# Final output staging widened to four slots at another address, and the Vector engine's second-half FFN split loop interleaved with gating of the saved left half

A Trainium2 kernel in raw Bass, reviewed for correctness before it was run.

## The reference

~~~python
import math
import jax, jax.numpy as jnp
from jax import lax
import numpy as np
D_MODEL = 1024
BATCH = 1
SEQ = 1024
DEPTH = 1
HEAD_DIM = 64
BLOCK = 128
WINDOW = 128
A_Q_HEADS = 8
A_KV_HEADS = 2
A_GROUP = A_Q_HEADS // A_KV_HEADS
B_HEADS = 8
N_BRANCHES = 2
ROPE_THETA = 10000.0
RMS_EPS = 1e-6
_ffn_raw = (8 * D_MODEL + 2) // 3
D_FF = ((_ffn_raw + 255) // 256) * 256
A_Q_W = A_Q_HEADS * HEAD_DIM
A_KV_W = A_KV_HEADS * HEAD_DIM
B_W = B_HEADS * HEAD_DIM
GATE_W = N_BRANCHES * D_MODEL
IN_SPLITS = [A_Q_W, A_KV_W, A_KV_W, B_W, B_W, B_W, B_HEADS, GATE_W]
IN_OFFSETS = list(np.cumsum(IN_SPLITS)[:-1])
IN_W = int(sum(IN_SPLITS))
N_ADA = 6
kernel_name = "hybrid_swa_sink_fox_gated_block"
def rms_norm(x, g):
    xf = x.astype(jnp.float32)
    y = xf * lax.rsqrt(jnp.mean(xf * xf, axis=-1, keepdims=True) + RMS_EPS)
    return (y * g.astype(jnp.float32)).astype(x.dtype)
def rope(x, positions):
    dh = x.shape[-1]
    inv_freq = 1.0 / (ROPE_THETA ** (jnp.arange(0, dh, 2, dtype=jnp.float32) / dh))
    ang = positions.astype(jnp.float32)[..., None] * inv_freq
    cos = jnp.cos(ang)[:, :, None, :]
    sin = jnp.sin(ang)[:, :, None, :]
    xf = x.astype(jnp.float32)
    x1, x2 = xf[..., : dh // 2], xf[..., dh // 2:]
    out = jnp.concatenate([x1 * cos - x2 * sin, x2 * cos + x1 * sin], axis=-1)
    return out.astype(x.dtype)
def sliding_window_gqa_sinks(q, k, v, sinks):
    B, S, _, dh = q.shape
    nb = S // BLOCK
    scale = 1.0 / math.sqrt(dh)
    qb = q.reshape(B, nb, BLOCK, A_KV_HEADS, A_GROUP, dh)
    pad = ((0, 0), (BLOCK, 0), (0, 0), (0, 0))
    kp = jnp.pad(k, pad).reshape(B, nb + 1, BLOCK, A_KV_HEADS, dh)
    vp = jnp.pad(v, pad).reshape(B, nb + 1, BLOCK, A_KV_HEADS, dh)
    kb = jnp.concatenate([kp[:, :-1], kp[:, 1:]], axis=2)
    vb = jnp.concatenate([vp[:, :-1], vp[:, 1:]], axis=2)
    s = jnp.einsum('bnqhgd,bnkhd->bnhgqk', qb, kb).astype(jnp.float32) * scale
    q_loc = jnp.arange(BLOCK) + BLOCK
    k_loc = jnp.arange(2 * BLOCK)
    rel = q_loc[:, None] - k_loc[None, :]
    band = (rel >= 0) & (rel < WINDOW)
    k_abs = jnp.arange(nb)[:, None] * BLOCK + k_loc[None, :] - BLOCK
    valid = band[None, :, :] & (k_abs >= 0)[:, None, :]
    s = jnp.where(valid[None, :, None, None], s, -jnp.inf)
    sink = sinks.astype(jnp.float32).reshape(1, 1, A_KV_HEADS, A_GROUP, 1, 1)
    m = jnp.maximum(jnp.max(s, axis=-1, keepdims=True), sink)
    p = jnp.exp(s - m)
    denom = jnp.sum(p, axis=-1, keepdims=True) + jnp.exp(sink - m)
    p = p / denom
    o = jnp.einsum('bnhgqk,bnkhd->bnqhgd', p, vb.astype(jnp.float32))
    return o.reshape(B, S, A_Q_HEADS * dh)
def forgetting_attention(q, k, v, log_f):
    B, S, H, dh = q.shape
    nb = S // BLOCK
    scale = 1.0 / math.sqrt(dh)
    cum = lax.cumsum(log_f, axis=1)
    cum_k = jnp.transpose(cum, (0, 2, 1))
    k_pos = jnp.arange(S)
    vf = v.astype(jnp.float32)
    def one_block(i):
        start = i * BLOCK
        qi = lax.dynamic_slice_in_dim(q, start, BLOCK, axis=1)
        ci = lax.dynamic_slice_in_dim(cum, start, BLOCK, axis=1)
        s = jnp.einsum('bqhd,bkhd->bhqk', qi, k).astype(jnp.float32) * scale
        s = s + jnp.transpose(ci, (0, 2, 1))[..., None] - cum_k[:, :, None, :]
        q_pos = start + jnp.arange(BLOCK)
        s = jnp.where((k_pos[None, :] <= q_pos[:, None])[None, None], s, -jnp.inf)
        p = jax.nn.softmax(s, axis=-1)
        return jnp.einsum('bhqk,bkhd->bqhd', p, vf)
    o = lax.map(one_block, jnp.arange(nb))
    return jnp.transpose(o, (1, 0, 2, 3, 4)).reshape(B, S, H * dh)
def setup_inputs(seed: int = 0) -> dict:
    key = jax.random.key(seed)
    ks = jax.random.split(key, 20)
    f32 = jnp.float32
    nrm = lambda k, shape, s: jax.random.normal(k, shape, f32) * s
    x = nrm(ks[0], (BATCH, SEQ, D_MODEL), 1.0)
    c = nrm(ks[1], (BATCH, D_MODEL), 1.0)
    positions = jnp.broadcast_to(jnp.arange(SEQ, dtype=jnp.int32), (BATCH, SEQ))
    w_ada = nrm(ks[2], (DEPTH, D_MODEL, N_ADA * D_MODEL), 0.5 * D_MODEL ** -0.5)
    b_ada = nrm(ks[3], (DEPTH, N_ADA * D_MODEL), 0.01)
    g_pre_mix = 1.0 + nrm(ks[4], (DEPTH, D_MODEL), 0.05)
    g_post_mix = 1.0 + nrm(ks[5], (DEPTH, D_MODEL), 0.05)
    w_in = nrm(ks[6], (DEPTH, D_MODEL, IN_W), D_MODEL ** -0.5)
    b_f = 1.0 + nrm(ks[7], (DEPTH, B_HEADS), 0.1)
    sinks = nrm(ks[8], (DEPTH, A_Q_HEADS), 0.5)
    w_branch_a = nrm(ks[9], (DEPTH, A_Q_W, D_MODEL), A_Q_W ** -0.5)
    w_branch_b = nrm(ks[10], (DEPTH, B_W, D_MODEL), B_W ** -0.5)
    w_out = nrm(ks[11], (DEPTH, D_MODEL, D_MODEL), D_MODEL ** -0.5)
    g_pre_ffn = 1.0 + nrm(ks[12], (DEPTH, D_MODEL), 0.05)
    g_post_ffn = 1.0 + nrm(ks[13], (DEPTH, D_MODEL), 0.05)
    w_ffn_in = nrm(ks[14], (DEPTH, D_MODEL, 2 * D_FF), D_MODEL ** -0.5)
    w_ffn_out = nrm(ks[15], (DEPTH, D_FF, D_MODEL), D_FF ** -0.5)
    return {"x": x, "c": c, "positions": positions, "w_ada": w_ada, "b_ada": b_ada,
            "g_pre_mix": g_pre_mix, "g_post_mix": g_post_mix, "w_in": w_in, "b_f": b_f,
            "sinks": sinks, "w_branch_a": w_branch_a, "w_branch_b": w_branch_b,
            "w_out": w_out, "g_pre_ffn": g_pre_ffn, "g_post_ffn": g_post_ffn,
            "w_ffn_in": w_ffn_in, "w_ffn_out": w_ffn_out}
def reference(x, c, positions, w_ada, b_ada, g_pre_mix, g_post_mix, w_in, b_f, sinks,
              w_branch_a, w_branch_b, w_out, g_pre_ffn, g_post_ffn, w_ffn_in, w_ffn_out):
    B, S, D = x.shape
    for l in range(DEPTH):
        ada = (c @ w_ada[l] + b_ada[l]).reshape(B, N_ADA, D)[:, :, None, :]
        shift_m, scale_m, gate_m = ada[:, 0], ada[:, 1], ada[:, 2]
        shift_f, scale_f, gate_f = ada[:, 3], ada[:, 4], ada[:, 5]
        h = rms_norm(x, g_pre_mix[l]) * (1.0 + scale_m) + shift_m
        proj = h @ w_in[l]
        qa, ka, va, qb, kb, vb, f_logit, gate_logit = jnp.split(proj, IN_OFFSETS, axis=-1)
        qa = rope(qa.reshape(B, S, A_Q_HEADS, HEAD_DIM), positions)
        ka = rope(ka.reshape(B, S, A_KV_HEADS, HEAD_DIM), positions)
        va = va.reshape(B, S, A_KV_HEADS, HEAD_DIM)
        o_a = sliding_window_gqa_sinks(qa, ka, va, sinks[l]).astype(x.dtype)
        log_f = jax.nn.log_sigmoid((f_logit + b_f[l]).astype(jnp.float32))
        o_b = forgetting_attention(qb.reshape(B, S, B_HEADS, HEAD_DIM),
                                   kb.reshape(B, S, B_HEADS, HEAD_DIM),
                                   vb.reshape(B, S, B_HEADS, HEAD_DIM), log_f).astype(x.dtype)
        gates = jax.nn.sigmoid(gate_logit).reshape(B, S, N_BRANCHES, D)
        merged = gates[:, :, 0] * (o_a @ w_branch_a[l]) + gates[:, :, 1] * (o_b @ w_branch_b[l])
        y = merged @ w_out[l]
        x = x + gate_m * rms_norm(y, g_post_mix[l])
        h = rms_norm(x, g_pre_ffn[l]) * (1.0 + scale_f) + shift_f
        gu = h @ w_ffn_in[l]
        g_part, u_part = gu[..., :D_FF], gu[..., D_FF:]
        y = (jax.nn.silu(g_part) * u_part) @ w_ffn_out[l]
        x = x + gate_f * rms_norm(y, g_post_ffn[l])
    return x
_drawn_inputs = setup_inputs
def setup_inputs(seed=0):
    import zlib
    import numpy as np
    out = dict(_drawn_inputs(seed))
    spreads = {}
    factors = {'b_ada': 3.299, 'b_f': 4.09, 'sinks': 8.0, 'g_post_ffn': 2.702}
    for name, (base, spread) in spreads.items():
        noise = np.random.default_rng([zlib.crc32(name.encode()), seed]).standard_normal(out[name].shape)
        drawn = base * np.exp(spread * noise) if base else spread * noise
        out[name] = __import__('jax').numpy.asarray(drawn.astype(out[name].dtype))
    for name, factor in factors.items():
        out[name] = (out[name] * factor).astype(out[name].dtype)
    return out
~~~

## The kernel before

This version passed the check below.

Parts that the change does not touch are left out, as marked.

~~~python
from contextlib import ExitStack
import math
import concourse.bass as bass
from concourse import mybir
F32 = mybir.dt.float32
F32R = mybir.dt.float32r
BF16 = mybir.dt.bfloat16
I32 = mybir.dt.int32
ALU = mybir.AluOpType
ACT = mybir.ActivationFunctionType
P = 128
HALF = 64
NT = 512
EPS = 1e-6
BIG = 3.0e38
MASKED = -1.0e30
ROUND = 1.5 * 2.0 ** 23
TURN = (6.28125, 0.0019350051879882812, 3.019813448190689e-07, 1.0253376273028358e-11)
PI_BELOW = 3.1415925
BR_BANK = (4, 5, 6, 3)
TERMS = ((0, 0), (0, 1), (1, 0))
def hybrid_layer(nc, x, c, positions, w_ada, b_ada, g_pre_mix, g_post_mix, w_in, b_f, sinks,
                 w_branch_a, w_branch_b, w_out, g_pre_ffn, g_post_ffn, w_ffn_in, w_ffn_out,
                 inv_freq, out):
    S, D = x.shape[1], x.shape[2]
    NTOK = S // P
    KD = D // P
    CH = S // NT
    FT = w_ffn_out.shape[1] // P
    DFF = FT * P
    HD = HALF
    A_Q, A_KV, B_H = sinks.shape[1], 2, b_f.shape[1]
    C_QA = 0
    C_KA = C_QA + A_Q * HD
    C_VA = C_KA + A_KV * HD
    C_QB = C_VA + A_KV * HD
    C_KB = C_QB + B_H * HD
    C_VB = C_KB + B_H * HD
    C_F = C_VB + B_H * HD
    C_G = C_F + B_H
    VB_W, VA_W = B_H * HD, A_KV * HD
    WV = VB_W + B_H + VA_W
    SM = 1.0 / math.sqrt(HD)
    assert (S, D, HD, VB_W, A_Q, B_H) == (1024, 1024, 64, 512, 8, 8)
    oT_dram = nc.dram_tensor("oT_dram", (8, P, S), F32, kind="Internal").ap()
    x1_dram = nc.dram_tensor("x1_dram", (NTOK, P, D), F32, kind="Internal").ap()
    ncum_dram = nc.dram_tensor("ncum_dram", (B_H, S), F32, kind="Internal").ap()
    base = (nc.sbuf_base + 63) // 64 * 64
    KB = 1024
# ... lines 50 to 87 left out
    P_END = (cursor[0] + 63) // 64 * 64
    H0 = P_END
    W0 = H0 + 64 * KB
    R0 = W0 + 24 * KB
    R_SIZE = nc.sbuf_usable_end - base - R0
    assert R_SIZE >= int(128.5 * KB), R_SIZE
    act_hl = [at(f"act_{s}", H0 + i * 32 * KB, [P, KD, S], F32R) for i, s in enumerate(("hi", "lo"))]
    wraw = at("wraw", W0, [P, 2, KD, P])
    w_hl = [at(f"w_{s}", W0 + (1 + i) * 8 * KB, [P, 2, KD, P], F32R) for i, s in enumerate(("hi", "lo"))]
    CS = 72 * KB + 8 * KD * WV
    wada = at("wada", R0, [P, 2, KD, NT])
# ... lines 99 to 102 left out
    wv_hl = [at(f"wv_{s}", R0 + 72 * KB + i * 4 * KD * WV, [P, KD, WV], F32R) for i, s in enumerate(("hi", "lo"))]
    wvraw = at("wvraw", W0, [P, KD, WV])
    xin = at("xin", R0 + 40 * KB, [P, NTOK, D])
    cs = at("cs", R0 + CS, [P, 2, 2, S])
    htmp = at("htmp", R0 + CS + 8 * KB, [P, 2, NT])
    junk = at("junk", R0 + CS + 12 * KB, [P, D])
    prow = at("prow", H0, [88, P])
    vb_hl = at("vb_hl", R0, [P, NTOK, B_H, 2, HD], F32R)
    va_hl = at("va_hl", R0 + 32 * KB, [P, NTOK, A_KV, 2, HD], F32R)
# ... lines 112 to 123 left out
    ob_hl = [at(f"ob_{s}", R0 + 32 * i * KB, [P, KD, S], F32R) for i, s in enumerate(("hi", "lo"))]
    merged = at("merged", R0 + 64 * KB, [P, KD, S])
    sg = at("sg", R0 + 96 * KB, [P, 4, NT])
    adaraw = at("adaraw", R0 + CS - 8 * KB, [P, 2, KD, P])
    ada_acc2 = at("ada_acc2", R0 + CS, [P, 4, P])
    grow = at("grow", R0 + CS, [P, 2, D])
    woraw = at("woraw", R0 + CS + 8 * KB, [P, 2, D])
    xr = at("xr", R0 + 64 * KB, [P, 2, D])
    x1 = at("x1", R0 + 72 * KB, [P, 2, D])
    xn = at("xn", R0 + 80 * KB, [P, 4, D])
    htmp2 = at("htmp2", R0 + 96 * KB, [P, 2, NT])
    junk2 = at("junk2", R0 + 100 * KB, [P, D])
    junk_x = at("junk_x", R0 + CS + 8 * KB, [P, D])
    diag = at("diag", R0 + 96 * KB, [P, 4, P])
    act_ff = at("act_ff", R0, [P, FT, S])
    sl = at("sl", R0 + CS - 8 * KB, [P, 4, NT])
    w2raw = at("w2raw", R0 + 88 * KB, [P, 2, NT])
    w2_hl = [at(f"w2_{s}", R0 + (92 + 4 * i) * KB, [P, 2, NT], F32R) for i, s in enumerate(("hi", "lo"))]
    ah_hl = [at(f"ah_{s}", H0 + 8 * i * KB, [P, 2, S], F32R) for i, s in enumerate(("hi", "lo"))]
    y0 = at("y0", H0 + 16 * KB, [P, NTOK, NT])
    x1r = at("x1r", H0 + 32 * KB, [P, 4, D])
    fin = at("fin", H0 + 48 * KB, [P, 2, D])
    junk3 = at("junk3", H0 + 56 * KB, [P, D])
    PAIRS = 8
    NU = PAIRS * NTOK * 2
    def parts(u):
        return u // 16, (u % 16) // 2, u % 2
    def width(u):
        p, i, _ = parts(u)
        return P * (min(i + 1, 2) if p < 4 else i + 1)
    def first_block(u):
        p, i, _ = parts(u)
        return max(i - 1, 0) if p < 4 else 0
    def scores_slot(u):
        return s_sb[:, u % 3] if u % 3 < 2 else s_sb2[:, :]
    def v_of(u, blk, lo):
        p, _, h = parts(u)
        v = va_hl[:, blk, h] if p < 4 else vb_hl[:, blk, 2 * (p - 4) + h]
        return v[:, 0] if lo else v.rearrange("p a d -> p (a d)")
    p_groups = {}
    o_group = {}
    group_kind = []
    np_groups = 0
# ... lines 167 to 178 left out
    CUM_STEP = 2
# ... lines 180 to 183 left out
    for p in range(PAIRS - 1):
        if p < 3:
            q_chunk[p + 1] = (len(chunks), len(chunks) + 1)
            for ch in range(CH):
                first, steps = 6 * ch, 6 + 4 * ch
                for s in range(steps):
                    mm_at[16 * p + first + s].append((len(chunks), 3 * KD * s // steps, 3 * KD * (s + 1) // steps))
                for part in range(4):
                    evac_at[16 * p + first + steps + part].append((len(chunks), part))
                chunk_bank.append(2 * ((len(chunks) + 1) % 2))
                chunks.append((p + 2, ch, q_hl, (p + 1) % 2, "rope"))
# ... lines 195 to 204 left out
    N_ROPE = 10
    N_ATT = 13
    N_BR = 3 * KD
    N_FF = N_ATT + N_BR
    N_ADA = 4 * KD
# ... lines 210 to 213 left out
    MIX_ORDER = [("residual", 0), ("residual", 1), ("norm", 0), ("residual", 2), ("norm", 1), ("norm", 2),
# ... lines 215 to 218 left out
    with ExitStack() as ctx:
        PS = ctx.enter_context(nc.psum_tensor("PS", [P, 8, NT], F32))
        def sem(name):
            return ctx.enter_context(nc.semaphore(name))
# ... lines 223 to 247 left out
        o_out = [sem(f"o_out{i}") for i in range(4)]
        dve_step, pool_step, act_step = sem("dve_step"), sem("pool_step"), sem("act_step")
        ob_in, ob_hi_ok, ob_split = sem("ob_in"), sem("ob_hi_ok"), sem("ob_split")
        g_ready, g_done = sem("g_ready"), sem("g_done")
        br_ready, br_taken, merged_ok = sem("br_ready"), sem("br_taken"), sem("merged_ok")
        wo_in = [sem("wo_in0"), sem("wo_in1")]
        wo_hi_ok, wo_split, m_hi_ok, m_split = sem("wo_hi_ok"), sem("wo_split"), sem("m_hi_ok"), sem("m_split")
        gcol_ok, diag_ok, grow_ready, grow_ok = sem("gcol_ok"), sem("diag_ok"), sem("grow_ready"), sem("grow_ok")
        xr_in = [sem("xr_in0"), sem("xr_in1")]
        x1_out = [sem("x1_out0"), sem("x1_out1")]
        y_ready, y_sq, y_var, y_rms = sem("y_ready"), sem("y_sq"), sem("y_var"), sem("y_rms")
        y_taken, x1_ok, x1_sq, x1_var, x1_rms = (sem("y_taken"), sem("x1_ok"), sem("x1_sq"), sem("x1_var"),
                                                          sem("x1_rms"))
        ff_ready, silu_ok, ff_ok = sem("ff_ready"), sem("silu_ok"), sem("ff_ok")
        w2_in = [sem("w2_in0"), sem("w2_in1")]
        w2_hi_ok, w2_split = sem("w2_hi_ok"), sem("w2_split")
        ah_hi_ok, ah_split, ah_used = sem("ah_hi_ok"), sem("ah_split"), sem("ah_used")
        z_ready, z_taken, z_sq, z_var, z_rms, fin_ok = (sem("z_ready"), sem("z_taken"), sem("z_sq"), sem("z_var"),
                                                        sem("z_rms"), sem("fin_ok"))
        y0_gated, z_prod, z_left = sem("y0_gated"), sem("z_prod"), sem("z_left")
        x1r_in = [sem(f"x1r_in{i}") for i in range(4)]
        done = [sem("done0"), sem("done1")]
        block = ctx.enter_context(nc.Block())
        w_in_v = w_in[0].rearrange("(k p) n -> p k n", p=P)
        w_ada_v = w_ada[0].rearrange("(k p) n -> p k n", p=P)
        w_out_v = w_out[0].rearrange("(k p) n -> k p n", p=P)
        w_a_v = w_branch_a[0].rearrange("(f g d) n -> f d g n", f=2, d=HD)
        w_b_v = w_branch_b[0].rearrange("(k p) n -> p k n", p=P)
        w_fi_v = w_ffn_in[0].rearrange("(k p) n -> p k n", p=P)
        w_fo_v = w_ffn_out[0].rearrange("(k p) n -> p k n", p=P)
        x_v = x[0].rearrange("(t p) d -> t p d", p=P)
        out_v = out[0].rearrange("(t p) d -> t p d", p=P)
        UNIT = 48
        @block.sync
        def _(sp):
            at_row = 0
            for src in (c, b_ada, g_pre_mix, g_post_mix, g_pre_ffn, g_post_ffn):
                n = src.shape[1] // P
                sp.dma_start(prow[at_row:at_row + n, :], src[0].rearrange("(r p) -> r p", p=P)).then_inc(par_in, 16)
                at_row += n
            sp.dma_start(bfb[:, :], b_f[0].partition_broadcast(P)).then_inc(bc_in, 16)
            sp.dma_start(sinkb[:, :], sinks[0].partition_broadcast(P)).then_inc(bc_in, 16)
            sp.dma_start(posi[:, :], positions[0].partition_broadcast(P)).then_inc(bc_in, 16)
# ... lines 291 to 304 left out
            for n in range(N_ATT):
# ... lines 306 to 316 left out
                if n > 5 and n % 2 == 0:
# ... lines 318 to 328 left out
                    sp.dma_start(cs[:, slot], ncum_dram[2 * (p - 4):2 * (p - 4) + 2, :].partition_broadcast(P))\
                        .then_inc(cum_in[slot], 16)
            with sp.Fori(1, KD // 2 + 1) as it:
                for mm in range(2):
                    col = it * (2 * P) + (mm - 2) * P
# ... lines 334 to 361 left out
            for t in range(NTOK):
                sp.wait_ge(x1_ok, t + 1)
                sp.dma_start(x1_dram[t], x1[:, t % 2]).then_inc(x1_out[t % 2], 16)
                if t + 2 < NTOK:
                    sp.dma_start(xr[:, t % 2], x_v[t + 2]).then_inc(xr_in[t % 2], 16)
            with sp.Fori(0, FT - 1) as it:
                for j in range(2):
                    n = N_FF + 2 + j
                    sp.wait_ge(w_split, it * 2 + (n - 1))
                    sp.dma_start(wraw[:, n % 2], w_fi_v[:, :, bass.ds(it * P + (P + j * DFF), P)])\
                        .then_inc(w_in_s[n % 2], UNIT)
            sp.wait_ge(xn_ok, 2 + NTOK)
            for half in range(2):
                with sp.Fori(0, FT // 2) as it:
                    for j in range(2):
                        sp.wait_ge(w2_split, it * 2 + (FT * half + j + 1))
                        sp.dma_start(w2raw[:, j], w_fo_v[:, bass.ds(it * 2 + j, 1), half * NT:(half + 1) * NT]
                                     .rearrange("p a n -> p (a n)")).then_inc(w2_in[j], 16)
                if half == 0:
                    sp.wait_ge(ff_ready, 4 * FT)
                    for i in range(2):
                        sp.wait_ge(x1_out[i], 16 * (NTOK // 2))
                    for t in range(4):
                        sp.dma_start(x1r[:, t], x1_dram[t]).then_inc(x1r_in[t], 16)
            for t in range(NTOK):
                sp.wait_ge(fin_ok, t + 1)
                sp.wait_ge(z_left, t + 1)
                sp.dma_start(out_v[t], fin[:, t % 2]).then_inc(done[t % 2], 16)
                if t + 4 < NTOK:
                    sp.dma_start(x1r[:, t % 4], x1_dram[t + 4]).then_inc(x1r_in[t % 4], 16)
            for i in range(2):
                sp.wait_ge(done[i], 16 * (NTOK // 2))
        @block.gpsimd
        def _(pool):
            step = [0]
            def link(ins):
                step[0] += 1
                ins.then_inc(pool_step, 1)
                pool.wait_ge(pool_step, step[0])
            link(pool.memset(ident[:, :], 0.0))
            link(pool.memset(ones[:, :], 1.0))
            link(pool.memset(band[:, :], 0.0))
            link(pool.affine_select(out=ident[:, :], in_=ident[:, :], compare_op=ALU.not_equal, fill=1.0,
                                    base=0, pattern=[[-1, P]], channel_multiplier=1))
            link(pool.affine_select(out=tri[:, :], in_=ones[:, :], compare_op=ALU.is_ge, fill=0.0,
                                    base=0, pattern=[[1, P]], channel_multiplier=-1))
            link(pool.affine_select(out=band[:, 0:P], in_=band[:, 0:P], compare_op=ALU.is_gt, fill=MASKED,
                                    base=0, pattern=[[1, P]], channel_multiplier=-1))
            link(pool.affine_select(out=band[:, P:2 * P], in_=band[:, P:2 * P], compare_op=ALU.is_ge, fill=MASKED,
                                    base=0, pattern=[[-1, P]], channel_multiplier=1))
            link(pool.tensor_copy(identb[:, :], ident[:, :]))
            link(pool.tensor_copy(causalb[:, :], band[:, P:2 * P]))
            for q in range(4):
# ... lines 415 to 434 left out
            def rope_chunk(j):
                n, ch, dst, slot, _ = chunks[j]
                cols = slice(ch * NT, (ch + 1) * NT)
                pool.wait_ge(proj_taken, j + 1)
                pool.tensor_tensor(rope_a[:, :], rope_a[:, :], rope_b[:, :], ALU.add).then_inc(rope_sum, 1)
                pool.wait_ge(rope_sum, j + 1)
                if j >= 4:
# ... lines 442 to 454 left out
            pool.wait_ge(proj_ready, len(chunks))
            with pool.Fori(0, KD // 2) as it:
                for mm in range(2):
                    for r in range(3):
# ... lines 459 to 475 left out
            for j in range(2):
                pool.wait_ge(ff_ready, 3 + j)
                n = N_FF + 2 + j
                split_unit(n % 2, UNIT * (n // 2 + 1), n)
            with pool.Fori(1, FT - 1) as it:
                for j in range(2):
                    n = N_FF + 2 + j
                    pool.wait_ge(ff_ready, it * 4 + (2 * j + 2))
                    split_unit(n % 2, it * UNIT + UNIT * (n // 2 + 1), it * 2 + n)
            for half in range(2):
                with pool.Fori(0, FT // 2) as it:
                    for j in range(2):
                        i0 = FT * half + j
                        pool.wait_ge(w2_in[j], it * 16 + 16 * (FT // 2 * half + 1))
                        pool.wait_ge(ah_used, it * 2 + (i0 + 1))
                        take_wait()
                        pool.tensor_copy(w2_hl[0][:, j], w2raw[:, j]).then_inc(w2_hi_ok, 1)
                        pool.wait_ge(w2_hi_ok, it * 2 + (i0 + 1))
                        pool.tensor_tensor(w2_hl[1][:, j], w2raw[:, j], w2_hl[0][:, j].bitcast(F32), ALU.subtract)\
                            .then_inc(w2_split, 1)
            for t in range(NTOK):
                pool.wait_ge(z_prod, t + 1)
                pool.wait_ge(x1r_in[t % 4], 16 * (t // 4 + 1))
                pool.tensor_tensor(fin[:, t % 2, NT:D], fin[:, t % 2, NT:D], x1r[:, t % 4, NT:D], ALU.add).then_inc(fin_ok, 1)
        @block.scalar
        def _(act):
            def norm_rows(half):
                act.wait_ge(x_in[half], 64)
                for t in range(4 * half, 4 * half + 4):
                    nc.scalar.activation(junk[:, :], xin[:, t], ACT.Square, accum_out=ssq[:, t:t + 1]).then_inc(ssq_ok, 1)
                    act.wait_ge(ssq_ok, t + 1)
                act.wait_ge(var_ok, half + 1)
                nc.scalar.activation(rms[:, 4 * half:4 * half + 4], var[:, 4 * half:4 * half + 4], ACT.Sqrt)\
                    .then_inc(rms_ok, 1)
                act.wait_ge(rstd_ok, half + 1)
                for t in range(4 * half, 4 * half + 4):
                    ins = nc.scalar.activation(xin[:, t], xin[:, t], ACT.Copy, scale=rstd[:, t:t + 1])
                ins.then_inc(xn_ok, 1)
            def h_hi_part(g, scale, shift):
                act.wait_ge(xt_ready, g + 1)
                k, half = g % KD, g // KD % 2
                nc.scalar.activation(act_hl[0][:, k, half * NT:(half + 1) * NT], PS[:, h_bank(g)], ACT.Identity,
                                     bias=shift[:, k:k + 1], scale=scale[:, k:k + 1]).then_inc(h_hi, 1)
            def v_hi_part(t):
                act.wait_ge(v_ready, 2 * t + 1)
# ... lines 521 to 539 left out
            nc.scalar.activation(cs[:, 0, 0], cs[:, 0, 0], ACT.Sin).then_inc(tables, 1)
            nc.scalar.activation(cs[:, 0, 1], cs[:, 0, 1], ACT.Sin, scale=sgn[:, 0:1]).then_inc(tables, 1)
            for t in range(3, NTOK):
                v_hi_part(t)
            def exps(u):
# ... lines 545 to 549 left out
                nc.scalar.activation(probs, probs, ACT.Exp, bias=nmax[:, u % 8:u % 8 + 1],
                                     scale=-1.0, accum_out=den[:, u % 8:u % 8 + 1]).then_inc(p_ready, 1)
            def group_hi(g, slot, n):
                act.wait_ge(grp_ready, g + 1)
# ... lines 554 to 568 left out
            act.wait_ge(absz_ok, 1)
            nc.scalar.activation(ez[:, :, :], absz[:, :, :], ACT.Exp, scale=-1.0).then_inc(ez_ok, 1)
            act.wait_ge(onep_ok, 1)
            nc.scalar.activation(lnp[:, :, :], onep[:, :, :], ACT.Ln).then_inc(lnp_ok, 1)
# ... lines 573 to 598 left out
            for p in range(8):
                outputs_hi(p)
            with act.Fori(0, KD // 2) as it:
                for mm in range(2):
                    for j in range(4):
# ... lines 604 to 615 left out
            for i in range(2):
                for hb in range(2):
                    act.wait_ge(grow_ready, 2 * i + hb + 1)
                    nc.scalar.activation(grow[:, i, hb * NT:(hb + 1) * NT], PS[:, 6 + hb], ACT.Copy).then_inc(grow_ok, 1)
            def y_squares(t):
                b = y_bank(t)
# ... lines 622 to 652 left out
            with act.Fori(1, FT // 2) as it:
                for ff in range(2):
                    for ch in range(CH):
                        act.wait_ge(ff_ready, it * 8 + (4 * ff + ch + 1))
                        act.wait_ge(ff_ok, it * 4 + (2 * ff + ch + 1))
                        silu(ff, ch)
            act.wait_ge(ff_ready, 4 * FT)
            act.wait_ge(ff_ok, 4 + 2 * FT)
            for half in range(2):
                with act.Fori(0, FT // 2) as it:
                    for j in range(2):
                        act.wait_ge(ah_used, it * 2 + (FT * half + j + 1))
                        nc.scalar.activation(ah_hl[0][:, j], act_ff[:, bass.ds(it * 2 + j, 1), :]
                                             .rearrange("p a n -> p (a n)"), ACT.Copy).then_inc(ah_hi_ok, 1)
                if half == 0:
                    for t in range(NTOK):
                        act.wait_ge(z_taken, t + 1)
                        if t > 0:
                            act.wait_ge(z_sq, t)
                        nc.scalar.activation(junk3[:, 0:NT], y0[:, t], ACT.Square, accum_out=ssq[:, 24 + t:25 + t])\
                            .then_inc(z_sq, 1)
            for t in range(NTOK):
                act.wait_ge(z_ready, NTOK + t + 1)
                act.wait_ge(z_sq, NTOK + t)
                nc.scalar.activation(junk3[:, 0:NT], PS[:, t], ACT.Square, accum_out=ssq_b[:, t:t + 1]).then_inc(z_sq, 1)
                act.wait_ge(z_var, t + 1)
                nc.scalar.activation(rms[:, 24 + t:25 + t], var[:, 24 + t:25 + t], ACT.Sqrt).then_inc(z_rms, 1)
        @block.vector
        def _(dve):
# ... lines 682 to 694 left out
            def norm_rows(half):
                cols = slice(4 * half, 4 * half + 4)
                dve.wait_ge(ssq_ok, 4 * half + 4)
                nc.vector.tensor_scalar(var[:, cols], ssq[:, cols], 1.0 / D, EPS, ALU.mult, ALU.add).then_inc(var_ok, 1)
                dve.wait_ge(rms_ok, half + 1)
                nc.vector.reciprocal(rstd[:, cols], rms[:, cols]).then_inc(rstd_ok, 1)
# ... lines 701 to 721 left out
            nc.vector.scalar_tensor_tensor(out=a_mix[:, :], in0=adac[:, KD:2 * KD], scalar=1.0,
                                           in1=pcols[:, 7 * KD:8 * KD], op0=ALU.add, op1=ALU.mult).then_inc(ada_taken, 1)
            dve.wait_ge(ada_taken, 1)
            def h_lo_part(g, scale, shift, tmp):
                k, half = g % KD, g // KD % 2
                dve.wait_ge(h_hi, g + 1)
                nc.vector.tensor_scalar(tmp[:, g % 2], PS[:, h_bank(g)], scale[:, k:k + 1], shift[:, k:k + 1],
                                        ALU.mult, ALU.add).then_inc(h_tmp, 1)
                dve.wait_ge(h_tmp, g + 1)
                cols = slice(half * NT, (half + 1) * NT)
# ... lines 732 to 747 left out
            for t in range(2):
                for g in range(KD + 4 * t, KD + 4 * t + 4):
                    h_lo_part(g, a_mix, adac, htmp)
                v_lo_part(t + 1)
            def rope_products(j, bank, part):
                ch = chunks[j][1]
                cols = slice(ch * NT, (ch + 1) * NT)
# ... lines 755 to 808 left out
            def normalise(tile):
# ... lines 810 to 815 left out
                link(nc.vector.tensor_copy(ot[:, tile % 2], sums[:, :, 1]))
                nc.vector.tensor_tensor(ot[:, tile % 2], sums[:, :, 0], ot[:, tile % 2], ALU.add).then_inc(o_taken, 1)
                dve.wait_ge(o_taken, tile + 1)
                dve.wait_ge(rden_ok, tile + 1)
# ... lines 820 to 827 left out
            dve.wait_ge(ez_ok, 1)
            nc.vector.tensor_scalar(onep[:, :, :], ez[:, :, :], 1.0, None, ALU.add).then_inc(onep_ok, 1)
            dve.wait_ge(onep_ok, 1)
            link(nc.vector.scalar_tensor_tensor(out=corr[:, :, :], in0=onep[:, :, :], scalar=-1.0, in1=ez[:, :, :],
# ... lines 832 to 866 left out
            for p in range(8):
                dve.wait_ge(ob_hi_ok, p + 1)
                nc.vector.tensor_tensor(ob_hl[1][:, p], merged[:, p], ob_hl[0][:, p].bitcast(F32), ALU.subtract)\
                    .then_inc(ob_split, 1)
            with dve.Fori(0, KD // 2) as it:
                for mm in range(2):
                    for j in range(4):
# ... lines 874 to 880 left out
                        nc.vector.tensor_reduce(out=ada_acc2[:, j], in_=adaraw[:, a % 2].rearrange("p k n -> p n k"),
                                                op=ALU.add, axis=mybir.AxisListType.X).then_inc(acc_ready, 1)
                    for j in range(4):
                        dve.wait_ge(g_done, it * 8 + (4 * mm + j + 5))
                        dve.wait_ge(br_ready, it * 8 + (4 * mm + j + 5))
                        nc.vector.tensor_tensor(sg[:, j], PS[:, BR_BANK[j]], sg[:, j], ALU.mult).then_inc(br_taken, 1)
                    for ch in range(CH):
                        dve.wait_ge(br_taken, it * 8 + (4 * mm + ch + 7))
                        nc.vector.tensor_tensor(merged[:, bass.ds(it * 2 + mm, 1), ch * NT:(ch + 1) * NT]
                                                .rearrange("p a n -> p (a n)"), sg[:, ch], sg[:, 2 + ch], ALU.add)\
                            .then_inc(merged_ok, 1)
            def merged_lo(k, half):
# ... lines 893 to 902 left out
            dve.wait_ge(ada_used, 4 + N_ADA)
            link(nc.vector.tensor_tensor(adac[:, 2 * KD:6 * KD], PS[:, 7, 0:N_ADA], pcols[:, 3 * KD:7 * KD], ALU.add))
            nc.vector.tensor_tensor(gm_col[:, 0:KD], adac[:, 2 * KD:3 * KD], pcols[:, 8 * KD:9 * KD], ALU.mult)
            nc.vector.tensor_tensor(gm_col[:, KD:2 * KD], adac[:, 5 * KD:6 * KD], pcols[:, 10 * KD:11 * KD], ALU.mult)
            link(nc.vector.scalar_tensor_tensor(out=a_ffn[:, :], in0=adac[:, 4 * KD:5 * KD], scalar=1.0,
                                                in1=pcols[:, 9 * KD:10 * KD], op0=ALU.add, op1=ALU.mult))
            for r in range(4):
                if r > 0:
# ... lines 911 to 916 left out
            def residual(t):
                b = y_bank(t)
                dve.wait_ge(y_sq, t + 1)
                nc.vector.tensor_scalar(var[:, 8 + t:9 + t], ssq[:, 8 + t:9 + t], 1.0 / D, EPS, ALU.mult, ALU.add).then_inc(y_var, 1)
                dve.wait_ge(y_rms, t + 1)
                link(nc.vector.reciprocal(rstd[:, 8 + t:9 + t], rms[:, 8 + t:9 + t]))
# ... lines 923 to 927 left out
                nc.vector.scalar_tensor_tensor(out=x1[:, t % 2], in0=PS[:, b:b + 2].rearrange("p a n -> p (a n)"),
                                               scalar=rstd[:, 8 + t:9 + t], in1=grow[:, 0], op0=ALU.mult,
                                               op1=ALU.mult).then_inc(y_taken, 1)
                dve.wait_ge(y_taken, t + 1)
                dve.wait_ge(xr_in[t % 2], 16 * (t // 2 + 1))
                nc.vector.tensor_tensor(x1[:, t % 2], x1[:, t % 2], xr[:, t % 2], ALU.add).then_inc(x1_ok, 1)
            def x1_norm(t):
                dve.wait_ge(x1_sq, t + 1)
                nc.vector.tensor_scalar(var[:, 16 + t:17 + t], ssq[:, 16 + t:17 + t], 1.0 / D, EPS, ALU.mult, ALU.add).then_inc(x1_var, 1)
                dve.wait_ge(x1_rms, t + 1)
                link(nc.vector.reciprocal(rstd[:, 16 + t:17 + t], rms[:, 16 + t:17 + t]))
# ... lines 939 to 941 left out
            def h_tmp_part(g):
# ... lines 943 to 946 left out
                nc.vector.tensor_scalar(htmp2[:, g % 2], PS[:, h_bank(g)], a_ffn[:, k:k + 1], adac[:, 3 * KD + k:3 * KD + k + 1],
                                        ALU.mult, ALU.add).then_inc(h_tmp, 1)
            for kind, t in MIX_ORDER:
                if kind == "residual":
                    residual(t)
                elif kind == "norm":
                    x1_norm(t)
                else:
                    for k in range(KD):
                        h_tmp_part(KD * (2 + t) + k)
            for ff in range(2):
                for ch in range(CH):
                    dve.wait_ge(silu_ok, 2 * ff + ch + 1)
                    dve.wait_ge(ff_ready, (2, 4, 7, 8)[2 * ff + ch])
                    nc.vector.tensor_tensor(act_ff[:, ff, ch * NT:(ch + 1) * NT], PS[:, 4 * (1 - ff) + 2 + ch],
                                            sl[:, 2 * ff + ch], ALU.mult).then_inc(ff_ok, 1)
            with dve.Fori(1, FT // 2) as it:
                for ff in range(2):
                    for ch in range(CH):
                        dve.wait_ge(silu_ok, it * 4 + (2 * ff + ch + 1))
                        dve.wait_ge(ff_ready, it * 8 + (4 * ff + 2 + ch + 1))
                        nc.vector.tensor_tensor(act_ff[:, bass.ds(it * 2 + ff, 1), ch * NT:(ch + 1) * NT]
                                                .rearrange("p a n -> p (a n)"), PS[:, 4 * (1 - ff) + 2 + ch],
                                                sl[:, 2 * ff + ch], ALU.mult).then_inc(ff_ok, 1)
            for half in range(2):
                with dve.Fori(0, FT // 2) as it:
                    for j in range(2):
                        dve.wait_ge(ah_hi_ok, it * 2 + (FT * half + j + 1))
                        nc.vector.tensor_tensor(ah_hl[1][:, j], act_ff[:, bass.ds(it * 2 + j, 1), :]
                                                .rearrange("p a n -> p (a n)"), ah_hl[0][:, j].bitcast(F32),
                                                ALU.subtract).then_inc(ah_split, 1)
                if half == 0:
                    for t in range(NTOK):
                        dve.wait_ge(z_ready, t + 1)
                        nc.vector.tensor_copy(y0[:, t], PS[:, t]).then_inc(z_taken, 1)
            for t in range(NTOK):
                dve.wait_ge(z_sq, t + 1)
                nc.vector.tensor_tensor(y0[:, t], y0[:, t], grow[:, 1, 0:NT], ALU.mult).then_inc(y0_gated, 1)
            def mean_square(t):
                dve.wait_ge(z_sq, NTOK + t + 1)
                link(nc.vector.tensor_tensor(ssq[:, 24 + t:25 + t], ssq[:, 24 + t:25 + t], ssq_b[:, t:t + 1], ALU.add))
                nc.vector.tensor_scalar(var[:, 24 + t:25 + t], ssq[:, 24 + t:25 + t], 1.0 / D, EPS, ALU.mult, ALU.add).then_inc(z_var, 1)
            mean_square(0)
            for t in range(NTOK):
                if t + 1 < NTOK:
                    mean_square(t + 1)
                dve.wait_ge(z_rms, t + 1)
                link(nc.vector.reciprocal(rstd[:, 24 + t:25 + t], rms[:, 24 + t:25 + t]))
                if t >= 2:
                    dve.wait_ge(done[t % 2], 16 * (t // 2))
                scale = rstd[:, 24 + t:25 + t]
                nc.vector.scalar_tensor_tensor(out=fin[:, t % 2, NT:D], in0=PS[:, t], scalar=scale, in1=grow[:, 1, NT:D],
                                               op0=ALU.mult, op1=ALU.mult).then_inc(z_prod, 1)
                dve.wait_ge(y0_gated, t + 1)
                dve.wait_ge(x1r_in[t % 4], 16 * (t // 4 + 1))
                nc.vector.scalar_tensor_tensor(out=fin[:, t % 2, 0:NT], in0=y0[:, t], scalar=scale, in1=x1r[:, t % 4, 0:NT],
                                               op0=ALU.mult, op1=ALU.add).then_inc(z_left, 1)
        @block.tensor
        def _(pe):
            def product(out_ap, lhs, rhs, first, last):
                for i, (a, b) in enumerate(TERMS):
                    ins = nc.tensor.matmul(out_ap, lhs[a], rhs[b], start=first and i == 0, stop=last and i == 2)
                return ins
            def transpose_group(g, src):
                k = g % KD
                if 4 <= g < 2 * KD:
                    pe.wait_ge(h_tmp, g - 3)
                elif g >= 2 * KD + 2:
                    pe.wait_ge(h_tmp, g - 1)
                for tt in range(4):
                    ins = nc.tensor.transpose(PS[:, h_bank(g), tt * P:(tt + 1) * P], src[:, tt, k * P:(k + 1) * P], ident[:, :])
                ins.then_inc(xt_ready, 1)
            pe.wait_ge(par_in, 96)
            pe.wait_ge(const_ok, 1)
            nc.tensor.transpose(PS[:, 5, 0:88], prow[:, :], ident[0:88, 0:88]).then_inc(prow_ready, 1)
            pe.wait_ge(xn_ok, 1)
            for g in range(4):
# ... lines 1024 to 1051 left out
            for t in range(2):
                for g in range(KD + 4 * t, KD + 4 * t + 4):
                    transpose_group(g, xin[:, 4:8])
                values(t + 1)
            def project(j, first, end):
                n, ch = chunks[j][:2]
                bank = chunk_bank[j]
                if first == 0:
# ... lines 1060 to 1064 left out
                    elif j >= 4:
                        before = max(i for i in range(j) if chunk_bank[i] == bank)
                        pe.wait_ge(proj_taken, before + 1)
                for m in range(first, end):
                    k, (a, b) = m // 3, TERMS[m % 3]
                    ins = nc.tensor.matmul(PS[:, bank], w_hl[a][:, n % 2, k], act_hl[b][:, k, ch * NT:(ch + 1) * NT],
                                           start=(m == 0), stop=(m == 3 * KD - 1))
                if end == 3 * KD:
                    ins.then_inc(proj_ready, 1)
            for j in range(4):
# ... lines 1075 to 1286 left out
            def down(t, j, first, last):
                return product(PS[:, t], [a[:, j, t * P:(t + 1) * P] for a in ah_hl], [w[:, j] for w in w2_hl], first, last)
            pe.wait_ge(ff_ok, 4 + 2 * FT)
            for half in range(2):
                def operands(it, j):
                    pe.wait_ge(ah_split, it * 2 + (FT * half + j + 1))
                    pe.wait_ge(w2_split, it * 2 + (FT * half + j + 3))
                for j in range(2):
                    operands(0, j)
                    for t in range(NTOK):
                        if half == 1 and j == 0:
                            pe.wait_ge(z_taken, t + 1)
                        ins = down(t, j, j == 0, False)
                        if half == 1 and j == 0 and t == 0:
# ... lines 1301 to 1308 left out
                if half == 0:
                    for j in range(2):
                        operands(FT // 2 - 1, j)
                        for t in range(NTOK):
                            ins = down(t, j, False, j == 1)
                            if j == 1:
                                ins.then_inc(z_ready, 1)
                        if j == 0:
                            ins.then_inc(ah_used, 1)
                else:
                    for j in range(2):
                        operands(FT // 2 - 1, j)
                    for t in range(NTOK):
                        for j in range(2):
                            ins = down(t, j, False, j == 1)
                        ins.then_inc(z_ready, 1)
_INS = ["x", "c", "positions", "w_ada", "b_ada", "g_pre_mix", "g_post_mix", "w_in", "b_f", "sinks", "w_branch_a",
        "w_branch_b", "w_out", "g_pre_ffn", "g_post_ffn", "w_ffn_in", "w_ffn_out"]
_OUT = ((1, 1024, 1024), "float32")
def _inverse_frequencies():
    import numpy as np
    half = np.arange(0, 64, 2, dtype=np.float32) / np.float32(64)
    return np.tile(np.float32(1.0) / (np.float32(10000.0) ** half), 4).reshape(128, 1).astype(np.float32)
def kernel(**inputs):
# ... lines 1333 to 1338 left out
    def give(name, a):
        arrays[f"in_{name}_dram"] = a
        args.append(nc.dram_tensor(f"in_{name}_dram", a.shape, mb.dt.from_np(a.dtype), kind="ExternalInput").ap())
# ... lines 1342 to 1344 left out
    args.append(nc.dram_tensor("out_0_dram", _OUT[0], mb.dt.from_np(np.dtype(_OUT[1])), kind="ExternalOutput").ap())
# ... lines 1346 to 1348 left out
~~~

## The change

The tail of the FFN is meant to run with fewer stalls. The staging buffer `fin` grows from two slots to four and takes over the space of the FFN input weights, with one `done` semaphore per slot, so that the final normalisation can run further ahead of the output DMAs. On the Vector engine, the multiplication of `y0` by the post-FFN gain row moves from after the second half's `ah` split loop into that loop, two token tiles at a time, so that it runs while TensorE is still multiplying.

~~~diff
--- before.py
+++ after.py
@@ -141,9 +141,9 @@
     w2_hl = [at(f"w2_{s}", R0 + (92 + 4 * i) * KB, [P, 2, NT], F32R) for i, s in enumerate(("hi", "lo"))]
     ah_hl = [at(f"ah_{s}", H0 + 8 * i * KB, [P, 2, S], F32R) for i, s in enumerate(("hi", "lo"))]
     y0 = at("y0", H0 + 16 * KB, [P, NTOK, NT])
     x1r = at("x1r", H0 + 32 * KB, [P, 4, D])
-    fin = at("fin", H0 + 48 * KB, [P, 2, D])
+    fin = at("fin", W0, [P, 4, D])
     junk3 = at("junk3", H0 + 56 * KB, [P, D])
     PAIRS = 8
     NU = PAIRS * NTOK * 2
     def parts(u):
@@ -265,9 +265,9 @@
         z_ready, z_taken, z_sq, z_var, z_rms, fin_ok = (sem("z_ready"), sem("z_taken"), sem("z_sq"), sem("z_var"),
                                                         sem("z_rms"), sem("fin_ok"))
         y0_gated, z_prod, z_left = sem("y0_gated"), sem("z_prod"), sem("z_left")
         x1r_in = [sem(f"x1r_in{i}") for i in range(4)]
-        done = [sem("done0"), sem("done1")]
+        done = [sem(f"done{i}") for i in range(4)]
         block = ctx.enter_context(nc.Block())
         w_in_v = w_in[0].rearrange("(k p) n -> p k n", p=P)
         w_ada_v = w_ada[0].rearrange("(k p) n -> p k n", p=P)
         w_out_v = w_out[0].rearrange("(k p) n -> k p n", p=P)
@@ -385,13 +385,13 @@
                         sp.dma_start(x1r[:, t], x1_dram[t]).then_inc(x1r_in[t], 16)
             for t in range(NTOK):
                 sp.wait_ge(fin_ok, t + 1)
                 sp.wait_ge(z_left, t + 1)
-                sp.dma_start(out_v[t], fin[:, t % 2]).then_inc(done[t % 2], 16)
+                sp.dma_start(out_v[t], fin[:, t % 4]).then_inc(done[t % 4], 16)
                 if t + 4 < NTOK:
                     sp.dma_start(x1r[:, t % 4], x1_dram[t + 4]).then_inc(x1r_in[t % 4], 16)
-            for i in range(2):
-                sp.wait_ge(done[i], 16 * (NTOK // 2))
+            for i in range(4):
+                sp.wait_ge(done[i], 16 * (NTOK // 4))
         @block.gpsimd
         def _(pool):
             step = [0]
             def link(ins):
@@ -495,9 +495,9 @@
                             .then_inc(w2_split, 1)
             for t in range(NTOK):
                 pool.wait_ge(z_prod, t + 1)
                 pool.wait_ge(x1r_in[t % 4], 16 * (t // 4 + 1))
-                pool.tensor_tensor(fin[:, t % 2, NT:D], fin[:, t % 2, NT:D], x1r[:, t % 4, NT:D], ALU.add).then_inc(fin_ok, 1)
+                pool.tensor_tensor(fin[:, t % 4, NT:D], fin[:, t % 4, NT:D], x1r[:, t % 4, NT:D], ALU.add).then_inc(fin_ok, 1)
         @block.scalar
         def _(act):
             def norm_rows(half):
                 act.wait_ge(x_in[half], 64)
@@ -967,22 +967,25 @@
                         dve.wait_ge(ff_ready, it * 8 + (4 * ff + 2 + ch + 1))
                         nc.vector.tensor_tensor(act_ff[:, bass.ds(it * 2 + ff, 1), ch * NT:(ch + 1) * NT]
                                                 .rearrange("p a n -> p (a n)"), PS[:, 4 * (1 - ff) + 2 + ch],
                                                 sl[:, 2 * ff + ch], ALU.mult).then_inc(ff_ok, 1)
-            for half in range(2):
-                with dve.Fori(0, FT // 2) as it:
+            def ff_lo(half, start, end):
+                with dve.Fori(start, end) as it:
                     for j in range(2):
                         dve.wait_ge(ah_hi_ok, it * 2 + (FT * half + j + 1))
                         nc.vector.tensor_tensor(ah_hl[1][:, j], act_ff[:, bass.ds(it * 2 + j, 1), :]
                                                 .rearrange("p a n -> p (a n)"), ah_hl[0][:, j].bitcast(F32),
                                                 ALU.subtract).then_inc(ah_split, 1)
-                if half == 0:
-                    for t in range(NTOK):
-                        dve.wait_ge(z_ready, t + 1)
-                        nc.vector.tensor_copy(y0[:, t], PS[:, t]).then_inc(z_taken, 1)
+            ff_lo(0, 0, FT // 2)
             for t in range(NTOK):
-                dve.wait_ge(z_sq, t + 1)
-                nc.vector.tensor_tensor(y0[:, t], y0[:, t], grow[:, 1, 0:NT], ALU.mult).then_inc(y0_gated, 1)
+                dve.wait_ge(z_ready, t + 1)
+                nc.vector.tensor_copy(y0[:, t], PS[:, t]).then_inc(z_taken, 1)
+            ff_lo(1, 0, 3)
+            for part in range(4):
+                for t in (2 * part, 2 * part + 1):
+                    dve.wait_ge(z_sq, t + 1)
+                    nc.vector.tensor_tensor(y0[:, t], y0[:, t], grow[:, 1, 0:NT], ALU.mult).then_inc(y0_gated, 1)
+                ff_lo(1, 3 + 2 * part, 5 + 2 * part)
             def mean_square(t):
                 dve.wait_ge(z_sq, NTOK + t + 1)
                 link(nc.vector.tensor_tensor(ssq[:, 24 + t:25 + t], ssq[:, 24 + t:25 + t], ssq_b[:, t:t + 1], ALU.add))
                 nc.vector.tensor_scalar(var[:, 24 + t:25 + t], ssq[:, 24 + t:25 + t], 1.0 / D, EPS, ALU.mult, ALU.add).then_inc(z_var, 1)
@@ -991,16 +994,16 @@
                 if t + 1 < NTOK:
                     mean_square(t + 1)
                 dve.wait_ge(z_rms, t + 1)
                 link(nc.vector.reciprocal(rstd[:, 24 + t:25 + t], rms[:, 24 + t:25 + t]))
-                if t >= 2:
-                    dve.wait_ge(done[t % 2], 16 * (t // 2))
+                if t >= 4:
+                    dve.wait_ge(done[t % 4], 16 * (t // 4))
                 scale = rstd[:, 24 + t:25 + t]
-                nc.vector.scalar_tensor_tensor(out=fin[:, t % 2, NT:D], in0=PS[:, t], scalar=scale, in1=grow[:, 1, NT:D],
+                nc.vector.scalar_tensor_tensor(out=fin[:, t % 4, NT:D], in0=PS[:, t], scalar=scale, in1=grow[:, 1, NT:D],
                                                op0=ALU.mult, op1=ALU.mult).then_inc(z_prod, 1)
                 dve.wait_ge(y0_gated, t + 1)
                 dve.wait_ge(x1r_in[t % 4], 16 * (t // 4 + 1))
-                nc.vector.scalar_tensor_tensor(out=fin[:, t % 2, 0:NT], in0=y0[:, t], scalar=scale, in1=x1r[:, t % 4, 0:NT],
+                nc.vector.scalar_tensor_tensor(out=fin[:, t % 4, 0:NT], in0=y0[:, t], scalar=scale, in1=x1r[:, t % 4, 0:NT],
                                                op0=ALU.mult, op1=ALU.add).then_inc(z_left, 1)
         @block.tensor
         def _(pe):
             def product(out_ap, lhs, rhs, first, last):
~~~

## The check

The check is the build for the chip, then a run in the instruction-level simulator with its race detector on. The run must end, and the outputs must be finite and agree with the reference within bounds. The ways it can end:

A. it passes
B. a data race: two accesses to the same memory (SBUF, PSUM or DRAM) that nothing orders, a PSUM bank conflict among them
C. a semaphore race: a wait that different increments can meet, or an increment or clear that is not ordered with a wait and can change what the wait sees
D. deadlock or hang: instructions wait on each other for ever, whether the build finds the cycle, the simulator stops, or the run times out
E. NaN or inf turns up in an output or on the way
F. wrong values: finite, but they differ from the reference by more than the check allows
G. a read of memory that was never written or still holds another tile's data, or an access out of bounds
H. the build refuses the kernel: no space, an operand or instruction that the hardware rules do not allow, or a check of the builder such as low-precision accumulation
I. the chip stops the program with an error

## The review, before the run

**`fin` at its new address (least trust).** `fin = at("fin", W0, [P, 4, D])` takes 4·1024·4 B = 16 KB per partition. That is exactly `wraw` (8 KB at `W0`) plus the high half of `w_hl` (8 KB at `W0 + 8 KB`), and it ends 8 KB below `R0`.

The first four writes to `fin` have no `done` wait, so something else must order them after the last use of the weights.
- TensorE reads `w_hl` in the FFN input product. With FT = 22, `ff_ready` ends at 4·22 = 88.
- VectorE's last wait in the `act_ff` loop is `it * 8 + (4 * ff + 2 + ch + 1)` at it=10, ff=1, ch=1, which is 88. It precedes every `fin` write.
- GpSimd's reads of `wraw` and writes of `w_hl` finish before `w_split`, which the matmuls need.
- The weight DMAs end at unit N_FF+2+1+2·20 = N_FF+43, the last of 44 units, so no prefetch arrives later.
- The down projection uses `w2raw` and `w2_hl` at R0+88 to R0+100 KB, and `ah_hl`, `y0`, `x1r` and `junk3` lie in H0. None of these touches W0.

Only a late buffer at W0 in the omitted declarations could upset this. `wvraw` is there too, but it belongs to the early value projection.

**Reuse of `fin` slots.** Tile t uses slot t%4 on VectorE, GpSimd and SP alike. For t = 4..7 VectorE waits `done[t % 4], 16 * (t // 4)` = 16, the full increment of tile t−4. That DMA was issued after both `fin_ok` and `z_left`, so GpSimd's in-place add and VectorE's left half are covered. The second DMA on a `done` semaphore cannot be issued until VectorE has passed that wait. Two DMAs in flight therefore never share one count, the hazard described in the Trainium skill's "DMA: Bandwidth & Descriptors". The final wait is 16·(8//4) = 32 on each of four semaphores, and each receives 2·16.

**`x1r`.** VectorE can now run further ahead of the stores, but `x1r` is still guarded by `x1r_in[t % 4]` at 16·(t//4+1). Its reload still follows `fin_ok` and `z_left` of the tile that used the slot.

**The split loop.** `ff_lo(1, 0, 3)` followed by ranges 3–5, 5–7, 7–9 and 9–11 covers all eleven trips once. `it` takes the actual loop value, as in `dve.Fori(1, FT // 2)`, so the `ah_hi_ok` targets and the `act_ff` index are unchanged. `ah_split` still reaches 44. Overwriting `ah_hl[1]` is ordered by ScalarE's `ah_used` wait ahead of `ah_hi_ok`.

**`y0`.** VectorE copies PSUM into `y0` and increments `z_taken`. ScalarE squares `y0` after that wait and increments `z_sq`. VectorE multiplies in place after `z_sq, t + 1`. This orders both ScalarE's read and VectorE's own read after write. The later use waits `y0_gated`. `grow[:, 1]` was written by ScalarE long before these `z_sq` increments.

**Deadlock.** ScalarE makes all eight first-half `z_sq` increments before its second-half `ah` loop. VectorE has made all eight `z_taken` increments before `ff_lo(1, 0, 3)`, and TensorE's second half needs those as well. By VectorE's first second-half `ah_hi_ok`, `z_sq` is already 8, so the interleaved waits cannot block. In the tail, `mean_square(t + 1)` needs ScalarE to have passed `z_var` t+1, which the previous `mean_square(t)` supplied.

**PSUM.** The moved multiplication touches no PSUM. Final reads of `PS[:, t]` still follow `z_ready` and then `z_rms`, and ScalarE's next square uses another bank.

**Build and numerics.** There are two more semaphores and four more short VectorE loops. Nothing visible suggests that either runs out. Shapes and dtypes are unchanged, and each element gets the same arithmetic.

Chances: A 93%, B 3%, C 0.5%, D 1%, E 0.3%, F 0.6%, G 0.3%, H 1.2%, I 0.1%.

Forecast: A

## The result

The version passed the check.

## Which parts matter

Each of these was run through the same check:

- the change without its part at lines 269 to 269 (from `done = [sem("done0"), sem("done1")]`) of the kernel before: was refused by the build ("IndexError: list index out of range /   line 1349, in kernel: hybrid_layer(nc, *args) /   line 281, in hybrid_layer: @block.sync")
- the change without its part at lines 389 to 499 (from `sp.dma_start(out_v[t], fin[:, t % 2]).then_inc(done[t % 2], 16)`) of the kernel before: failed with a data race ("RaceCondition: Single-core race (core 0) / READ(fin_141) without proper synchronization with prior op WRITE(fin_141) which is Pool instruction #436, but this READ is only synchronized with Pool instructions through #435. / Prior Instruction I-938 :  PL TensorTensor wait:S[x1r_in0]>=16 out=[dt.float32@fin_141_set+512:[[4096, 128], [1, 512]]] in=[dt.float32@fin_141_set+512:[[4096, 128], [1, 512]], dt.float32@x1r_140_set+512:[[4096, 128], [1, 512]]] op=AluOpType.add  update:S[fin_ok]++1")
- the change without its part at lines 978 to 984 (from `if half == 0:`) of the kernel before: deadlocked ("DeadlockException: Deadlock detected! / simulate(): machine quiescent with 20 timeline(s) still parked — deadlock: /   core 0 I-10194: parked on SemWait { wait: SyncWait { sync_type: semaphore, id: 215, ant_name: Some("ah_split"), wait_mode: sem_ge_imm, wait_value: Some(1), wait_reg: None }, receive_overhead_ns: 12 }")

## Why

**Staging slots.** VectorE, GpSimd and SP must all name the same `fin` slot. All now use `t % 4`, and `done` has four entries.

For tiles 4 to 7, VectorE waits `dve.wait_ge(done[t % 4], 16 * (t // 4))`, which is 16. That increment comes from the store of tile t−4. SP issues that store only after `sp.wait_ge(fin_ok, t + 1)` and `sp.wait_ge(z_left, t + 1)` for the same tile. GpSimd's add, VectorE's left half and the DMA's read are therefore all finished before the slot is overwritten. Each `done` semaphore gets two increments of 16, and SP's last wait asks for 16·(8//4) = 32.

**What the mixed version shows.** In the run without the part at lines 389 to 499, SP and GpSimd stayed on `t % 2` while VectorE used `t % 4`. It failed with a data race on `fin`.
- The prior write is the GpSimd add that waits `S[x1r_in0]>=16`, with output at offset 512. Only t = 0 has that semaphore and that value, so it is tile 0 in slot 0.
- The message does not print the reader. Among the printed accesses, GpSimd's own add for t = 2 fits: under `t % 2` it reads slot 0 again, and neither of its own waits, on `z_prod` 3 and on `x1r_in[2]`, follows `fin_ok` 1.
- SP's stores do not fit, because each waits on `fin_ok`. VectorE only writes `fin`.

In the passing version the same GpSimd re-read happens at t = 4. There it is ordered by `z_prod` 5, which follows VectorE's `done[0]` wait, which follows tile 0's store and so `fin_ok` 1. The `done` wait on VectorE thus also orders GpSimd against itself.

**Semaphore list.** With the two-entry list kept, the build stopped with "IndexError: list index out of range" in the SP block, since `done[t % 4]` needs four.

**Split loop.** FT is 22, so each half has 11 trips. The calls cover 0–3, 3–5, 5–7, 7–9 and 9–11, each trip once. `it` keeps its absolute value, so waits and indices match those of the single loop, and `ah_split` ends at 44.

In the run without the part at lines 978 to 984, `ff_lo` was defined but never called. The waiter shown asks for `ah_split` to reach 1. The printed line that fits is TensorE's first `operands(0, 0)` of half 0, before its first down-projection matmul. The only printed increment is inside `ff_lo`. VectorE goes straight from the `act_ff` loop to the gating loop and never makes it. This shows that the calls are needed. It says nothing about where the range is cut.

**Gating between trips.** The `z_sq` values 1 to 8 come from ScalarE's first-half squares, whose printed waits are on `z_taken` and on the preceding square's `z_sq`. VectorE makes all eight `z_taken` increments before `ff_lo(1, 0, 3)`. No gating wait depends on second-half work, so it cannot close a cycle. ScalarE's read of `y0[:, t]` is ordered before the in-place multiply by `dve.wait_ge(z_sq, t + 1)`.

**Address.** `fin` covers 16 KB from W0, the space of `wraw` and the high half of `w_hl`. VectorE's wait for `ff_ready` 88 in the `act_ff` loop comes before any `fin` write. The passing run found no conflict there.

**Not settled.** The address change and the `done` wait on VectorE were not run separately. Some buffer declarations and most of TensorE's FFN code are left out, so the W0 argument rests partly on the full run. A `fin` with fewer slots under `t % 4`, or a different cut of the trips, was not run. No time was measured.

## On a chip

The Trainium skill's "SBUF — State Buffer" says that a Vector instruction with two SBUF inputs and a GpSimd instruction that reads SBUF exclude each other for the whole instruction. The gating multiply now sits among `ff_lo`'s subtractions, where GpSimd may be splitting the `w2` weights, so whether the interleaving saves time is open. Nothing shown is a run or a timing on a chip.

## The review in hindsight

The forecast was right. The step that decided it was following one slot through every engine: "Tile t uses slot t%4 on VectorE, GpSimd and SP alike", with `done` at 16 tied back to both `fin_ok` and `z_left`. The run with SP and GpSimd left on `t % 2` shows that this agreement is needed.

The deadlock argument also holds: it found that the gating waits need only first-half `z_sq`, and the run passed.

One small gap remains. The review treated the `done` wait as protection for VectorE's overwrite and did not say that the same chain also orders GpSimd's own re-read of the slot, which is the access the mixed version most likely tripped on. The review's least trusted place, the W0 address, was closed with real counts as far as the printed lines allow, and no partial run tests it alone.

## What to carry to other kernels

When a staging buffer gets more slots, change the slot index on every engine that touches it, together with the semaphore list, the reuse wait and the final wait. Here a mix of `t % 2` and `t % 4` raced and a list left at two entries did not build. Also check each engine against its own earlier access to a slot, since a reuse wait held by another engine may be all that orders it. When a loop becomes a helper called over sub-ranges, confirm that the calls cover every trip once and that no wait placed between them needs work from a later trip.
